# A change to a kernel

A Trainium2 kernel in Tile for eight cores. Each change is traced through the code before it is run; then its result is given, and at the end why.

## The inputs

From the reference program:

~~~python
D_MODEL = 1024
BATCH = 1
SEQ = 1024
DEPTH = 1
D_MIX = D_MODEL
DIFF_WIDTH = D_MIX // 2
DIFF_HEADS = 4
DIFF_QK_DIM = 64
DIFF_V_DIM = DIFF_WIDTH // DIFF_HEADS
NSA_WIDTH = D_MIX - DIFF_WIDTH
NSA_HEADS = 8
NSA_HEAD_DIM = NSA_WIDTH // NSA_HEADS
NSA_KV_HEADS = 2
NSA_GROUP = NSA_HEADS // NSA_KV_HEADS
CMP_BLOCK = 32
CMP_STRIDE = 16
CMP_HIDDEN = 256
SEL_BLOCK = 64
SEL_TOPK = 8
N_LOCAL_BLOCKS = 2
FORCE_BONUS = 1000.0
WINDOW = 512
Q_BLOCK = 128
SEL_Q_BLOCK = 32
RMS_EPS = 1e-6
NEG_BIG = -1e30
COL_DIFF_Q = DIFF_HEADS * 2 * DIFF_QK_DIM
COL_DIFF_K = DIFF_HEADS * 2 * DIFF_QK_DIM
COL_DIFF_V = DIFF_WIDTH
COL_DIFF_Z = DIFF_WIDTH
COL_NSA_Q = NSA_WIDTH
COL_NSA_KV = 6 * NSA_KV_HEADS * NSA_HEAD_DIM
COL_NSA_Z = NSA_WIDTH
COL_NSA_GATE = 3 * NSA_HEADS
IN_COLS = COL_DIFF_Q + COL_DIFF_K + COL_DIFF_V + COL_DIFF_Z + COL_NSA_Q + COL_NSA_KV + COL_NSA_Z + COL_NSA_GATE
kernel_name = 'hymba_diffattn_nsa_block'
_drawn_inputs = setup_float32
def setup_float32(seed: int = 0) -> dict:
    key = jax.random.key(0)
    ks = jax.random.split(key, 20)
    f32 = jnp.float32
    nrm = lambda k, shape, s: jax.random.normal(k, shape, f32) * s
    return {
        'x': nrm(ks[0], (BATCH, SEQ, D_MODEL), 1.0),
        'norm_g': 1.0 + nrm(ks[1], (DEPTH, D_MODEL), 0.02),
        'w_in': nrm(ks[2], (DEPTH, D_MODEL, IN_COLS), D_MODEL ** -0.5),
        'diff_q_norm_g': 1.0 + nrm(ks[3], (DEPTH, DIFF_QK_DIM), 0.02),
        'diff_k_norm_g': 1.0 + nrm(ks[4], (DEPTH, DIFF_QK_DIM), 0.02),
        'diff_lambda_q1': nrm(ks[5], (DEPTH, DIFF_QK_DIM), 0.1),
        'diff_lambda_k1': nrm(ks[6], (DEPTH, DIFF_QK_DIM), 0.1),
        'diff_lambda_q2': nrm(ks[7], (DEPTH, DIFF_QK_DIM), 0.1),
        'diff_lambda_k2': nrm(ks[8], (DEPTH, DIFF_QK_DIM), 0.1),
        'diff_subln_g': 1.0 + nrm(ks[9], (DEPTH, DIFF_V_DIM), 0.02),
        'nsa_q_norm_g': 1.0 + nrm(ks[10], (DEPTH, NSA_HEAD_DIM), 0.02),
        'nsa_k_norm_g': 1.0 + nrm(ks[11], (DEPTH, 3, NSA_HEAD_DIM), 0.02),
        'cmp_pos': nrm(ks[12], (DEPTH, 2, CMP_BLOCK, NSA_HEAD_DIM), 0.1),
        'cmp_w1': nrm(ks[13], (DEPTH, 2, CMP_BLOCK * NSA_HEAD_DIM, CMP_HIDDEN), (CMP_BLOCK * NSA_HEAD_DIM) ** -0.5),
        'cmp_b1': nrm(ks[14], (DEPTH, 2, CMP_HIDDEN), 0.01),
        'cmp_w2': nrm(ks[15], (DEPTH, 2, CMP_HIDDEN, NSA_HEAD_DIM), CMP_HIDDEN ** -0.5),
        'w_out': nrm(ks[16], (DEPTH, D_MIX, D_MODEL), D_MIX ** -0.5),
    }
def setup_float32(seed=0):
    import zlib
    import numpy as np
    out = dict(_drawn_inputs(seed))
    spreads = {}
    factors = {'norm_g': 3.926,
     'diff_q_norm_g': 7.458,
     'diff_k_norm_g': 8.0,
     'diff_lambda_q1': 200.0,
     'diff_lambda_q2': 2.972,
     'diff_lambda_k2': 4.558,
     'diff_subln_g': 23.568,
     'nsa_q_norm_g': 8.0,
     'nsa_k_norm_g': 8.0,
     'cmp_pos': 5.695,
     'cmp_b1': 36.641}
    for name, (base, spread) in spreads.items():
        noise = np.random.default_rng([zlib.crc32(name.encode()), seed]).standard_normal(out[name].shape)
        drawn = base * np.exp(spread * noise) if base else spread * noise
        out[name] = __import__('jax').numpy.asarray(drawn.astype(out[name].dtype))
    for name, factor in factors.items():
        out[name] = (out[name] * factor).astype(out[name].dtype)
    return out
def setup_inputs():
    return {k: jnp.asarray(v).astype(jnp.bfloat16) for k, v in setup_float32(0).items()}
~~~

## The kernel

This version passes the check below.

~~~python
import collections
import itertools
from contextlib import ExitStack
import numpy as np
import concourse.bass as bass
import concourse.tile as tile
from concourse import mybir
from concourse.kernels.custom_comms.operand import DstId, remote_transfer
from concourse.libnrt import PhysicalAddress, logical_to_physical_core_id
from concourse.replica_groups import get_dma_mask_from_physical
F16, BF16, F32 = mybir.dt.float16, mybir.dt.bfloat16, mybir.dt.float32
ACT = mybir.ActivationFunctionType
OP = mybir.AluOpType
AX = mybir.AxisListType
EPS = 1e-6
BIG = 32768.0
KA = 128
C_DQ, C_DK, C_DV, C_KSW, C_KCV, C_VSW, C_NQ, C_NZ, C_NG, C_DZ, C_END = (
    0, 256, 512, 768, 896, 1024, 1152, 1408, 1664, 1688, 1944)
T_ID, T_BIG, T_BD, T_C4, T_W4, T_CMP, T_END = 0, 128, 256, 384, 512, 640, 1144
M_W, M_C, M_D, M_END = 0, 128, 640, 1152
NEG = -1e30
def input_shard_spec():
    return {}
def _rows(b0, b1):
    while b0 < b1:
        n = min(b1 - b0, {0: 4, 1: 1, 2: 2, 3: 1}[b0 % 4])
        yield b0, b0 + n
        b0 += n
def _peer(arm, r):
    phys = logical_to_physical_core_id(arm.logical - arm.logical % 8 + r, arm.node_id_4)
    return PhysicalAddress.from_phys(phys, node_id=arm.node_id_4)
def _tables():
    i = np.arange(32)
    s16 = np.zeros((4, 128, T_END), np.float32)
    f32 = np.zeros((4, 128, 120), np.float32)
    msk = np.zeros((4, 128, M_END), np.float32)
    ktn = np.zeros((32, 1024), np.float32)
    posn = (4 * i[None, :] + np.arange(4)[:, None]).reshape(128)
    neg = lambda ok: np.where(ok, 0.0, -BIG)
    bd = np.zeros((128, 128)); bd[:64, :64] = 1; bd[64:, 64:] = 1
    tk = (128 * np.arange(8)[:, None] + posn[None, :]).reshape(1024)
    ktn[0:16] = 1000.0 * (tk[None, :] // 64 == np.arange(16)[:, None])
    ktn[16] = tk
    for j in range(4):
        qpos = 4 * i + j
        s16[j, :, T_ID:T_ID + 128] = np.eye(128)
        s16[j, :, T_BIG:T_BIG + 128] = BIG * np.eye(128)
        s16[j, :, T_BD:T_BD + 128] = bd
        s16[j, :, T_C4:T_C4 + 128] = np.tile(neg(posn[:, None] <= qpos[None, :]), (1, 4))
        s16[j, :, T_W4:T_W4 + 128] = np.tile(neg(posn[:, None] > qpos[None, :]), (1, 4))
        late = np.where(posn[None, :] <= qpos[:, None], 0.0, NEG)
        msk[j, :, M_W:M_W + 128] = np.tile(np.where(posn[None, :] > qpos[:, None], 0.0, NEG), (4, 1))
        msk[j, :, M_C + 384:M_C + 512] = np.tile(late, (4, 1))
        for b in range(4):
            msk[j, 32 * b:32 * b + 32, M_D + 128 * b:M_D + 128 * b + 128] = late
            msk[j, 32 * b:32 * b + 32, M_D + 128 * b + 128:] = NEG
        t = 128 * np.arange(8)[None, :] + qpos[:, None]
        ok = (16 * np.arange(63) + 31)[None, None, :] <= t[:, :, None]
        s16[j, :, T_CMP:T_CMP + 504] = np.broadcast_to(neg(ok)[None], (4, 32, 8, 63)).reshape(128, 504)
        f32[j, :, 0:32] = np.tile(np.eye(32), (4, 1))
        cs, ss = 16 * np.arange(63)[:, None], 64 * np.arange(16)[None, :]
        f32[j, :63, 32:48] = (cs < ss + 64) & (cs + 32 > ss)
        for T in range(2):
            tt = (128 * (4 * T + np.arange(4))[:, None] + qpos[None, :]).reshape(128)
            blk = tt // 64
            jb = np.arange(16)[None, :]
            valid = jb <= blk[:, None]
            forced = valid & ((jb == 0) | (jb >= blk[:, None] - 1))
            f32[j, :, 48 + 16 * T:64 + 16 * T] = valid
            f32[j, :, 80 + 16 * T:96 + 16 * T] = np.where(valid, 0.0, -1.0) + 1000.0 * forced
        f32[j, :, 112] = np.tile(qpos >= 31, 4)
    qn = np.zeros((2, 32, 8, 4, 32), np.float32)
    qd = np.zeros((2, 32, 4, 256), np.float32)
    for g in range(2):
        for h in range(4):
            qn[g, 16, :, h, :] = 2.0 ** -(4 * g + h + 1)
            qd[g, 16, h] = 2.0 ** (-2 * (2 * g + h // 2 + 1))
    h16 = np.float16
    pm = lambda a, dt: np.ascontiguousarray(a.transpose(1, 0, 2)).astype(dt)
    return (pm(s16, h16), pm(f32, np.float32), pm(msk, mybir.dt.np(BF16)), ktn.astype(h16),
            pm(qn.reshape(2, 32, 1024), h16), pm(qd.reshape(2, 32, 1024), h16))
def kernel(tc, ins, outs):
    nc = tc.nc
    t16, t32, tmk, tkn, tqn, tqd = [nc.inline_tensor(a, name=n) for a, n in zip(
        _tables(), ("ctab", "ftab", "mtab", "kntab", "qntab", "qdtab"))]
    x = ins["x"][0]
    w_in = ins["w_in"][0].rearrange("(dt p) c -> p dt c", p=128)
    w_out = ins["w_out"][0]
    out = outs[0][0]
    pid = nc.partition_id()
    jj = pid % 4
    gg = pid // 4
    MM = nc.tensor.matmul
    nc.scalar.preload_act_table_set("natural_log_exp_and_others")
    groups = [list(range(8))]
    with tc.sbuf_pool(name="cst", bufs=1) as cst, tc.sbuf_pool(name="wk", bufs=2) as wk, \
            ExitStack() as stk:
        ps = None
        def T(shape, dt, name):
            return cst.tile(shape, dt, name=name)
        def one_ps(dt=F32, name="one"):
            return ps.tile([128, 512 if dt == F32 else 1024], dt, name=name, tag="one")
        def sm_ps(dt=F32, name="sm"):
            return ps.tile([128, 512 if dt == F32 else 1024], dt, name=name, tag="one")
        def acc_ps(name="acc"):
            return ps.tile([128, 512], F32, name=name, tag="acc", bufs=3)
        sp, ac = nc.sync.dma_start, nc.scalar.dma_start
        ld = nc.gpsimd.dma_start
        xr = x.rearrange("(T q r) d -> q r T d", T=2, r=4)
        xb = T([128, 2, 1024], BF16, "xb")
        wt = cst.tile([128, 8, C_END], BF16, name="wt", tag="w")
        c16 = T([128, T_END], F16, "c16")
        c32 = T([128, 120], F32, "c32")
        cm16 = T([128, M_END], BF16, "cm16")
        pr = T([16, 128], BF16, "pr")
        pr2 = T([9, 128], BF16, "pr2")
        ac(c16[:, 0:T_C4], t16[:, 0, 0:T_C4])
        ac(pr[8:16, :], ins["norm_g"][0].rearrange("(t p) -> t p", p=128))
        posv = ins["cmp_pos"][0].rearrange("v (s r) d -> s r v d", r=4)
        ac(pr[0:8, :].rearrange("s (v d) -> s v d", v=2).unsqueeze(1), posv[:, bass.ds(jj, 1), :, :])
        for Th in range(2):
            sp(xb[:, Th:Th + 1, :], xr[:, bass.ds(jj, 1), Th, :])
        for k, ap in ((0, ins["diff_q_norm_g"][0:1]), (1, ins["diff_k_norm_g"][0:1]),
                      (2, ins["nsa_q_norm_g"][0:1]), (4, ins["nsa_k_norm_g"][0, 0:1])):
            for half in range(2):
                ld(pr2[k:k + 1, 64 * half:64 * half + 64], ap)
        ld(pr2[3:4, :].rearrange("o (v d) -> o v d", v=2), ins["nsa_k_norm_g"][0:1, 1:3])
        ld(pr2[5:9, :], ins["cmp_b1"][0].rearrange("v (h p) -> (v h) p", p=128))
        def wload(dst, n, off):
            sp(wt[:, :, dst:dst + n], w_in[:, :, bass.ds(off, n)])
        g64 = gg * 64
        wload(C_KCV, 64, 2560 + g64)
        wload(C_KCV + 64, 64, 2688 + g64)
        w1 = T([128, 8, 256], BF16, "w1")
        w1v = ins["cmp_w1"][0].rearrange("v (s r d) n -> v d r s n", s=8, r=4, d=64)
        for kv in range(2):
            sp(w1[64 * kv:64 * kv + 64].unsqueeze(1), w1v[kv][:, bass.ds(jj, 1), :, :])
        wload(C_KSW, 64, 2816 + g64)
        wload(C_KSW + 64, 64, 3072 + g64)
        wload(C_VSW, 64, 2944 + g64)
        wload(C_VSW + 64, 64, 3200 + g64)
        wload(C_DK, 256, 512 + gg * 256)
        wload(C_DV, 256, 1024 + gg * 256)
        wload(C_NQ, 256, 2048 + gg * 256)
        wload(C_DQ, 256, gg * 256)
        w2 = T([128, 2, 2, 64], BF16, "w2")
        kS, kW = T([128, 8, 4, 32], F16, "kS"), T([128, 8, 4, 32], F16, "kW")
        kD = T([128, 4, 8, 4, 32], F16, "kD")
        qS, qW = T([128, 8, 4, 32], F16, "qS"), T([128, 8, 4, 32], F16, "qW")
        qD = T([128, 4, 8, 32], F16, "qD")
        fl = lambda ap: ap.rearrange("p b h i -> p (b h i)")
        kSf, kWf = fl(kS[:]), fl(kW[:])
        kDf = kD[:].rearrange("p h b j i -> p h (b j i)")
        qDf = qD[:].rearrange("p h b i -> p h (b i)")
        sgb = T([128, 128], BF16, "sgb")
        lamv = T([128, 4, 64], BF16, "lamv")
        def late_loads(q):
            q(c16[:, T_C4:].unsqueeze(1), t16[:, bass.ds(jj, 1), T_C4:])
            q(cm16[:].unsqueeze(1), tmk[:, bass.ds(jj, 1), :])
            q(w2[:], ins["cmp_w2"][0].rearrange("v (h p) d -> p v h d", p=128))
            q(fl(qW[64:96]).unsqueeze(1), tqn[:, bass.ds(gg, 1), :])
            q(kWf[64:96, :], tkn[:, :])
            q(wt[:, :, C_NZ:C_NZ + 256], w_in[:, :, bass.ds(3328 + gg * 256, 256)])
            q(wt[:, :, C_NG:C_NG + 24], w_in[:, :, 3840:3864])
            for c in range(4):
                q(kDf[64:96, c, :], tkn[:, :])
            q(qD[64:96].rearrange("p h b i -> p (h b i)").unsqueeze(1), tqd[:, bass.ds(gg, 1), :])
            q(wt[:, :, C_DZ:C_DZ + 256], w_in[:, :, bass.ds(1536 + gg * 256, 256)])
            q(c32[:].unsqueeze(1), t32[:, bass.ds(jj, 1), :])
            q(fl(qS[64:96]).unsqueeze(1), tqn[:, bass.ds(gg, 1), :])
            q(kSf[64:96, :], tkn[:, :])
            q(sgb[:], ins["diff_subln_g"][0:1, :].to_broadcast([128, 128]))
            for k, n in enumerate(("diff_lambda_q1", "diff_lambda_k1", "diff_lambda_q2", "diff_lambda_k2")):
                q(lamv[:, k, :], ins[n][0:1, :].to_broadcast([128, 64]))
        epsb = T([128, 2], F32, "epsb")
        nc.vector.memset(epsb[:, 0:1], 64 * EPS)
        nc.vector.memset(epsb[:, 1:2], EPS)
        mC4, mW4 = c16[:, T_C4:T_C4 + 128], c16[:, T_W4:T_W4 + 128]
        mCmp = c16[:, T_CMP:T_CMP + 504]
        ident, bigI, bd64 = c16[:, T_ID:T_ID + 128], c16[:, T_BIG:T_BIG + 128], c16[:, T_BD:T_BD + 128]
        hs = T([128, 4, 64], F16, "hs")
        nc.gpsimd.memset(hs[:, :, 63:64], 0.0)
        e2v = T([128, 2, 2, 65], F16, "e2v")
        e3v = T([128, 2, 2, 129], F16, "e3v")
        nc.vector.memset(e2v[:, :, :, 64:65], 1.0)
        nc.vector.memset(e3v[:, :, :, 128:129], 1.0)
        nc.vector.memset(kDf[96:128, 0:2], 1.0)
        nc.gpsimd.memset(kWf[96:128, :], 1.0)
        nc.gpsimd.memset(fl(qW[96:128]), 0.0)
        nc.gpsimd.memset(kDf[96:128, 2], 1.0)
        nc.gpsimd.memset(kDf[96:128, 3], 1.0)
        nc.gpsimd.memset(qDf[96:128], 0.0)
        nc.gpsimd.memset(fl(qS[96:128]), 0.0)
        nc.gpsimd.memset(kSf[96:128, :], 1.0)
        EN = mybir.EngineType
        STT = nc.vector.scalar_tensor_tensor
        TT = nc.vector.tensor_tensor
        land1 = T([128, 4, 256], F16, "land1")
        land2 = T([128, 4, 256], F16, "land2")
        land3 = T([128, 4, 512], F16, "land3")
        vSW = T([128, 4, 2, 2, 65], F16, "vSW")
        vD = T([128, 4, 2, 2, 129], F16, "vD")
        recv = {n: T([128, w], F16, n) for n, w in (("r0", 512), ("rD1", 256), ("rN1", 256))}
        everys = [T([128, 8, 512], BF16, f"every{k}") for k in range(2)]
        cc = stk.enter_context(tc.collective(
            replica_groups=groups, sems=8,
            shared_outs=[t[:] for t in (land1, land2, land3, vSW, vD, *recv.values(), *everys)]))
        sems = iter(cc.sems)
        pre = ExitStack()
        ps = pre.enter_context(tc.psum_pool(name="pre", bufs=8))
        man = tc.manual_schedule(engines={EN.PE, EN.Activation, EN.DVE})
        man.__enter__()
        gvf = T([128, 16], F32, "gvf")
        gv2 = T([128, 12], F32, "gv2")
        gk = T([128, 4], F32, "gk")
        xT = T([128, 8, 2, 128], F16, "xT")
        ssq = T([128, 2], F32, "ssq")
        rx = T([128, 2], F32, "rx")
        tps = {}
        def xsq(b, dve=False):
            sq = wk.tile([128, 1024], F16, name="sq")
            if dve:
                nc.vector.tensor_tensor_reduce(sq[:], xb[:, b, :], xb[:, b, :], 1.0, 0.0, OP.mult, OP.add, ssq[:, b:b + 1])
            else:
                nc.scalar.activation(sq[:], xb[:, b, :], ACT.Square, accum_out=ssq[:, b:b + 1])
            nc.scalar.activation(rx[:, b:b + 1], ssq[:, b:b + 1], ACT.Ln, bias=epsb[:, 1:2], scale=1.0 / 1024)
            nc.scalar.activation(rx[:, b:b + 1], rx[:, b:b + 1], ACT.Exp, scale=-0.5)
        def xtp(b):
            xs = wk.tile([128, 1024], F16, name="xs")
            nc.vector.tensor_scalar(xs[:], xb[:, b, :], rx[:, b:b + 1], None, OP.mult)
            tp = tps[b] = one_ps(F16, "tp")
            for dt in range(8):
                nc.tensor.transpose(tp[:, dt * 128:dt * 128 + 128], xs[:, dt * 128:dt * 128 + 128], ident)
        def xev(b):
            TT(xT[:, :, b, :], tps[b][:].rearrange("p (t q) -> p t q", t=8),
               gvf[:, 8:16].unsqueeze(2).to_broadcast([128, 8, 128]), OP.mult)
        own = lambda dt: xT[:, dt].rearrange("p b q -> p (b q)")
        def proj(c0, n, rhs, pt=None, k0=0):
            pt = pt or one_ps()
            for k in range(k0, n // 256):
                for dt in range(8):
                    MM(pt[:, 256 * k:256 * k + 256], wt[:, dt, c0 + 128 * k:c0 + 128 * k + 128], rhs(dt), start=dt == 0, stop=dt == 7)
            return pt[:, :n]
        def vproj(c0, n):
            pt = one_ps()
            for t in range(2):
                for dt in range(8):
                    MM(pt[:, n * t:n * t + n], xT[:, dt, t, :], wt[:, dt, c0:c0 + n], start=dt == 0, stop=dt == 7)
            return pt[:, :2 * n]
        def square(pt, n):
            q2 = wk.tile([128, 512], BF16, name="q2")
            nc.scalar.activation(q2[:, :n], pt, ACT.Square)
            return q2
        def rstd(q2, n):
            s_ = one_ps(name="sp")
            MM(s_[:, :n], bd64, q2[:, :n], start=True, stop=True)
            rs = wk.tile([128, 512], F32, name="rs")
            nc.scalar.activation(rs[:, :n], s_[:, :n], ACT.Ln, bias=epsb[:, 0:1])
            nc.scalar.activation(rs[:, :n], rs[:, :n], ACT.Exp, scale=-0.5)
            return rs
        def sigmoid(e):
            nc.vector.tensor_scalar(e, e, 1e18, 1.0, OP.min, OP.add)
            nc.scalar.activation(e, e, ACT.Ln)
            nc.scalar.activation(e, e, ACT.Exp, scale=-1.0)
        def group_gather(land, mine, vland=None, vmine=None):
            sem = next(sems)
            for arm in tc.SwitchCoreId([EN.Pool], n=256):
                me = arm.logical % 8
                sends, vsends = [], []
                for k in range(4):
                    pa = _peer(arm, me - me % 4 + k)
                    reach = get_dma_mask_from_physical(arm.pa.phys, pa.phys)
                    engines = [e for e in range(16) if reach >> e & 1][4 * k:4 * k + 4]
                    to = [DstId(rid=pa.rid, pnc=pa.pnc)]
                    sends.append(remote_transfer(dst_ids=to, dma_engine_mask=sum(1 << e for e in engines),
                                                 remote_sem=sem.sem, src=mine, dst=land[:, me % 4, :]))
                    for b, e in enumerate(engines if vland is not None else ()):
                        r = 32 * (me % 4)
                        vsends.append(remote_transfer(
                            dst_ids=to, dma_engine_mask=1 << e, remote_sem=sem.sem,
                            src=vmine[32 * b:32 * b + 32].rearrange("p t h d -> p (t h d)"),
                            dst=vland[r:r + 32, b].rearrange("p t h d -> p (t h d)")))
                cc.remote_dma_fused(sends)
                if vsends:
                    cc.remote_dma_fused(vsends)
            if vland is None:
                cc.wait_inc(sem, 16, acquire=[land[:]])
            else:
                cc.wait_inc(sem, 32, acquire=[land[:], vland[:]])
        def gather_first(land, mine):
            sem = next(sems)
            for arm in tc.SwitchCoreId([EN.Pool], n=256):
                me = arm.logical % 8
                total = sum(bin(get_dma_mask_from_physical(_peer(arm, k).phys, _peer(arm, 0).phys)).count("1")
                            for k in range(8))
                pa = _peer(arm, 0)
                cc.remote_dma_fused([remote_transfer(
                    dst_ids=[DstId(rid=pa.rid, pnc=pa.pnc)],
                    dma_engine_mask=get_dma_mask_from_physical(arm.pa.phys, pa.phys),
                    remote_sem=sem.sem, src=mine, dst=land[:, me, :])])
                if me == 0:
                    cc.wait_inc(sem, total, acquire=[land[:]])
        xsq(0)
        xsq(1, True)
        warm = one_ps(name="warm")
        def warm_up(n):
            for _ in range(n):
                MM(warm[:, 0:384], ident, c16[:, 0:384], start=True, stop=True)
        warm_up(10)
        xtp(0)
        prp = one_ps(name="prp")
        MM(prp[:, 0:16], pr[:, :], ident[0:16, 0:16], start=True, stop=True)
        nc.vector.tensor_copy(gvf[:], prp[:, 0:16])
        warm_up(4)
        xtp(1)
        xev(0)
        TT(xT[:, 4:8, 1, :], tps[1][:, 512:1024].rearrange("p (t q) -> p t q", t=4),
           gvf[:, 12:16].unsqueeze(2).to_broadcast([128, 4, 128]), OP.mult)
        for dt in range(4):
            nc.scalar.activation(xT[:, dt, 1, :], tps[1][:, 128 * dt:128 * dt + 128], ACT.Copy, scale=gvf[:, 8 + dt:9 + dt])
        kvA, kvB = T([128, 256], F16, "kvA"), T([128, 256], F16, "kvB")
        warm_up(6)
        pt = proj(C_KCV, 256, own)
        for k, dst in enumerate((kvA, kvB)):
            TT(dst[:].rearrange("p (m s) -> p m s", s=4), pt.rearrange("p (m s) -> p m s", s=4),
               gvf[:, 4 * k:4 * k + 4].unsqueeze(1).to_broadcast([128, 64, 4]), OP.add)
        pk = proj(C_KSW, 256, own)
        q2k = square(pk, 256)
        hp_ = [one_ps(name="hps%d" % kv) for kv in range(2)]
        for ht in range(2):
            for s in range(8):
                src = kvA if s < 4 else kvB
                for kv in range(2):
                    sl = slice(64 * kv, 64 * kv + 64)
                    MM(hp_[kv][:, 64 * ht:64 * ht + 63], w1[sl, s, 128 * ht:128 * ht + 128],
                       src[sl, :].rearrange("p (m s) -> p s m", s=4)[:, s % 4, s // 4:s // 4 + 63],
                       start=s == 0, stop=s == 7)
        for kv in range(2):
            nc.vector.tensor_copy(hs[:, 2 * kv:2 * kv + 2, 0:63],
                                  hp_[kv][:, 0:128].rearrange("p (k m) -> p k m", k=2)[:, :, 0:63])
        group_gather(land1, hs[:].rearrange("p k m -> p (k m)"))
        pv = vproj(C_VSW, 128)
        prp = one_ps(name="prp")
        MM(prp[:, 0:9], pr2[:, :], ident[0:9, 0:9], start=True, stop=True)
        nc.vector.tensor_copy(gv2[:, 0:9], prp[:, 0:9])
        nc.vector.tensor_scalar(gk[:], gv2[:, 1:5], 8.0, None, OP.mult)
        e2k = T([128, 256], F16, "e2k")
        rsk = rstd(q2k, 256)
        STT(e2k[:], pk, gk[:, 2:3], rsk[:, :256], OP.mult, OP.mult)
        nc.vector.memset(c16[0:1, T_C4:T_C4 + 2], 0.0)
        nc.scalar.copy(e2v[:, :, :, 0:64], pv.rearrange("p (t h d) -> p t h d", t=2, h=2))
        group_gather(land2, e2k[:], vSW, e2v)
        late_loads(sp)
        pdk = proj(C_DK, 512, own)
        q2d = square(pdk, 512)
        pdv = vproj(C_DV, 256)
        e3k = T([128, 512], F16, "e3k")
        rsd = rstd(q2d, 512)
        STT(e3k[:], pdk, gk[:, 0:1], rsd[:], OP.mult, OP.mult)
        nc.scalar.copy(e3v[:, :, :, 0:128], pdv.rearrange("p (t h d) -> p t h d", t=2, h=2))
        group_gather(land3, e3k[:], vD, e3v)
        pnq = proj(C_NQ, 512, own)
        q2n = square(pnq, 512)
        hq = one_ps(name="hq")
        for j in range(4):
            MM(hq[:, 0:256], ident, land1[:, j, :], start=j == 0, stop=j == 3)
        u = T([128, 2, 256], F32, "u")
        TT(u[:, 0, :].rearrange("p (k m) -> p k m", k=4), hq[:, 0:256].rearrange("p (k m) -> p k m", k=4),
           gv2[:, 5:9].unsqueeze(2).to_broadcast([128, 4, 64]), OP.add)
        nc.scalar.activation(u[:, 1, :], u[:, 0, :], ACT.Exp, scale=-1.0)
        pdq_ = one_ps()
        proj(C_DQ, 256, own, pdq_)
        l2 = lambda sl: land2[sl].rearrange("p j (b i) -> p b j i", b=8)
        sigmoid(u[:, 1, :])
        rsn = rstd(q2n, 512)
        pdq = proj(C_DQ, 512, own, pdq_, 1)
        hT = T([128, 2, 2, 64], F16, "hT")
        TT(hT[:].rearrange("p a b m -> p (a b m)"), u[:, 0, :], u[:, 1, :], OP.mult)
        nc.vector.tensor_copy(kW[0:64], l2(slice(64, 128)))
        for h in range(4):
            sl, c0 = slice(64 * (h % 2), 64 * (h % 2) + 64), 256 * (h // 2)
            v = lambda a: a.rearrange("p (b i) -> p b i", i=32)
            STT(qS[0:64, :, h, :], v(pnq[sl, c0:c0 + 256]), gv2[sl, 2:3], v(rsn[sl, c0:c0 + 256]), OP.mult, OP.mult)
        q2q = square(pdq, 512)
        nc.vector.tensor_copy(qW[0:64], qS[0:64])
        later = collections.deque()
        zD = T([128, 2, 256], F32, "zD")
        zN = T([128, 2, 256], F32, "zN")
        gN = T([128, 2, 3, 4], F32, "gN")
        zst = {}
        def zproj(key, c0, n, t):
            pt = one_ps(name="zps")
            for dt in range(8):
                MM(pt[:, :n], xT[:, dt, t, :], wt[:, dt, c0:c0 + n], start=dt == 0, stop=dt == 7)
            th = wk.tile([128, 280], F32, name="th", bufs=4)
            zc = wk.tile([128, 256], F32, name="zc", bufs=4)
            nc.scalar.activation(th[:, :n], pt[:, :n], ACT.Exp, scale=-1.0)
            nc.scalar.copy(zc[:], pt[:, 0:256])
            zst[key] = zc, th
            return lambda: sigmoid(th[:, :n])
        def zfin_n(Th):
            zc, th = zst["n", Th]
            nc.gpsimd.tensor_tensor(zN[:, Th, :], th[:, 0:256], zc[:], OP.mult)
            nc.gpsimd.tensor_copy(gN[:, Th].unsqueeze(2),
                                  th[:, 256:280].rearrange("p (c g h) -> p c g h", c=3, g=2)[:, :, bass.ds(gg, 1), :])
        def zfin_d(Th):
            zc, th = zst["d", Th]
            zd = zD[:, Th, :].rearrange("p (h d) -> p h d", h=2)
            nc.gpsimd.tensor_tensor(zD[:, Th, :], th[:, 0:256], zc[:], OP.mult)
            nc.gpsimd.tensor_tensor(zd, zd, sgf[:].unsqueeze(1).to_broadcast([128, 2, 128]), OP.mult)
        def row_max(dst, lq, kf, tiles):
            for k, (o, e, m) in enumerate(tiles):
                n = 128 * (e - o)
                S = one_ps(name="S")
                MM(S[:, 0:n], lq, kf[0:KA, 128 * o:128 * e], start=True, stop=True)
                d = dst[:, k:k + 1]
                if m is None:
                    nc.vector.tensor_reduce(d, S[:, 0:n], AX.X, OP.max)
                else:
                    scr = wk.tile([128, 512], BF16, name="scr")
                    nc.vector.tensor_tensor_reduce(scr[:, 0:n], S[:, 0:n], cm16[:, m:m + n], 1.0, -3e38, OP.add, OP.max, d)
                yield
        nms = {n: T([128, 8, 2], F16, "nm" + n) for n in "wsd"}
        def max_row(name, Th, put):
            nm = nms[name][:, 4 * Th:4 * Th + 4]
            if Th:
                TT(nm[:, :, 0:1], nm[:, :, 0:1], nm[:, :, 1:2], OP.max)
            yield
            mr = one_ps(name="mr")
            for k in range(4):
                MM(mr[96:97, 128 * k:128 * k + 128], nm[:, k, 0:1], ident, start=True, stop=True)
            yield
            put(mr[96:97, :])
            yield
        def nsa_max(kf, qt, win, name, Th):
            for b in range(4 * Th, 4 * Th + 4):
                if b < 4:
                    tiles = [(0, b + 1, M_C + 384 - 128 * b)]
                elif win:
                    tiles = [(b - 4, b, M_W), (b, b + 1, M_C + 384)]
                else:
                    tiles = [(0, 4, None), (4, b + 1, M_C + 384 - 128 * (b - 4))]
                yield from row_max(nms[name][:, b], qt[0:KA, b].rearrange("p h i -> p (h i)"), kf, tiles)
            yield from max_row(name, Th, lambda r: nc.scalar.mul(
                qt[96:97, 4 * Th:4 * Th + 4].rearrange("p b h i -> p (b h i)"), r, -1.0))
        def diff_max(Th):
            for c in range(4):
                yield from row_max(nms["d"][:, 4 * Th + c], qDf[0:KA, c, 128 * Th:128 * Th + 128], kDf[:, c],
                                   [(0, 4, None), (4, 8, M_D)] if Th else [(0, 4, M_D)])
            yield from max_row("d", Th, lambda r: nc.scalar.mul(
                qDf[96:97, :, 128 * Th:128 * Th + 128], r.rearrange("p (h q) -> p h q", h=4), -1.0))
        def run(g):
            for _ in g:
                pass
        def flush():
            while later:
                later.popleft()()
        def weave(a, b, n=1):
            a, b = iter(a), iter(b)
            live = True
            while live:
                live = False
                for g, k in ((a, n), (b, 1)):
                    for _ in range(k):
                        if later:
                            later.popleft()()
                        if next(g, g) is not g:
                            live = True
        sg0 = zproj(("n", 0), C_NZ, 280, 0)
        kcp = one_ps(name="kcp")
        for ht in range(2):
            MM(kcp[0:64, 0:63], w2[:, 0, ht, :], hT[:, 0, ht, 0:63], start=ht == 0, stop=ht == 1)
        for ht in range(2):
            MM(kcp[0:63, 64:128], hT[:, 1, ht, 0:63], w2[:, 1, ht, :], start=ht == 0, stop=ht == 1)
        k2 = wk.tile([64, 64], BF16, name="k2")
        nc.scalar.activation(k2[:, 0:63], kcp[0:64, 0:63], ACT.Square)
        sg1 = zproj(("n", 1), C_NZ, 280, 1)
        sg0()
        ksp = one_ps(name="ksp")
        MM(ksp[0:64, 0:63], bd64[0:64, 0:64], k2[:, 0:63], start=True, stop=True)
        krs = wk.tile([64, 64], F32, name="krs")
        nc.scalar.activation(krs[:, 0:63], ksp[0:64, 0:63], ACT.Ln, bias=epsb[0:64, 0:1])
        nc.scalar.activation(krs[:, 0:63], krs[:, 0:63], ACT.Exp, scale=-0.5)
        kc = T([64, 64], F16, "kc")
        STT(kc[:, 0:63], kcp[0:64, 0:63], gk[0:64, 3:4], krs[:, 0:63], OP.mult, OP.mult)
        vc = T([64, 64], F16, "vc")
        nc.vector.tensor_copy(vc[0:63, :], kcp[0:63, 64:128])
        rsq = rstd(q2q, 512)
        w0 = nsa_max(kWf, qW, True, "w", 0)
        for _ in range(4):
            next(w0)
        for hd in range(2):
            for c in range(2):
                kcopy = nc.gpsimd.tensor_copy(
                    kD[0:64, 2 * hd + c], land3[64 * c:64 * c + 64, :, 256 * hd:256 * hd + 256].rearrange(
                        "p j (b i) -> p b j i", b=8))
        with tc.issue_after(kcopy.ins):
            nc.gpsimd.tensor_copy(kS[0:64], l2(slice(0, 64)))
        pc16 = T([128, 8, 63], F16, "pc16")
        sc = one_ps(name="sc")
        MM(sc[:, 0:504], bigI, mCmp, start=True, stop=True)
        for b in range(8):
            MM(sc[:, 63 * b:63 * b + 63], qS[0:64, b].rearrange("p h i -> p (h i)"), kc[:, 0:63],
               start=False, stop=True, skip_group_check=True)
        sc3 = sc[:, 0:504].rearrange("p (b c) -> p b c", b=8)
        sgd0 = zproj(("d", 0), C_DZ, 256, 0)
        cm = T([128, 8], F32, "cm")
        nc.vector.tensor_reduce(cm[:], sc3, AX.X, OP.max)
        pc = T([128, 8, 63], F32, "pc")
        TT(pc[:], sc3, cm[:].unsqueeze(2).to_broadcast([128, 8, 63]), OP.subtract)
        nc.scalar.activation(pc[:], pc[:], ACT.Exp)
        run(w0)
        for hd in range(2):
            for c in range(2):
                sl = slice(64 * c, 64 * c + 64)
                cs_ = slice(256 * hd, 256 * hd + 256)
                STT(qDf[0:64, 2 * hd + c], pdq[sl, cs_], gv2[sl, 0:1], rsq[sl, cs_], OP.mult, OP.mult)
        cs = T([128, 8], F32, "cs")
        nc.vector.tensor_reduce(cs[:], pc[:], AX.X, OP.add)
        nc.vector.reciprocal(cs[:], cs[:])
        TT(cs[:, 0:1], cs[:, 0:1], c32[:, 112:113], OP.mult)
        TT(pc[:], pc[:], cs[:].unsqueeze(2).to_broadcast([128, 8, 63]), OP.mult)
        nc.gpsimd.tensor_copy(pc16[:], pc[:])
        sg1()
        sgd1 = zproj(("d", 1), C_DZ, 256, 1)
        d0 = diff_max(0)
        for _ in range(4):
            next(d0)
        sgd0()
        run(d0)
        sgd1()
        pre.close()
        ps = stk.enter_context(tc.psum_pool(name="ps", bufs=5))
        woT = cst.tile([128, 8, C_END], BF16, name="woT", tag="w")
        sp(woT[:, :, 0:1024], w_out.rearrange("(k p) n -> p k n", p=128))
        xres = T([128, 2, 512], BF16, "xres")
        for Th in range(2):
            for nh in range(2):
                sp(xres[64 * nh:64 * nh + 64, Th, :], x[bass.ds(pid * 64 + 512 * Th, 64), 512 * nh:512 * nh + 512])
        ims = T([64, 256], F32, "ims")
        score = T([128, 2, 16], F32, "score")
        top = T([128, 2, 8], F32, "top")
        rep = T([128, 2, 16], F32, "rep")
        selb = T([128, 2, 16], F16, "selb")
        def selection():
            im = sm_ps(name="im")
            for b in range(8):
                MM(im[0:63, 32 * b:32 * b + 32], pc[:, b, :], c32[:, 0:32], start=True, stop=True)
            nc.vector.tensor_copy(ims[0:63, :], im[0:63, 0:256])
            yield
            ip = sm_ps(name="ip")
            for Th in range(2):
                MM(ip[:, 16 * Th:16 * Th + 16], ims[0:63, 128 * Th:128 * Th + 128], c32[0:63, 32:48], start=True, stop=True)
            fs = lambda t: t[:].rearrange("p t s -> p (t s)")
            TT(fs(score), ip[:, 0:32], c32[:, 48:80], OP.mult)
            TT(fs(score), fs(score), c32[:, 80:112], OP.add)
            for Th in range(2):
                nc.vector.max(top[:, Th, :], score[:, Th, :])
                nc.vector.match_replace(rep[:, Th, :], top[:, Th, :], score[:, Th, :], -5.0e4)
            nc.vector.tensor_scalar(fs(selb), fs(rep), -4.0e4, -30000.0, OP.is_gt, OP.mult)
            yield
            sp_ = sm_ps(F16, "selT")
            for Th in range(2):
                nc.tensor.transpose(sp_[0:16, 128 * Th:128 * Th + 128], selb[:, Th, :], ident)
            nc.vector.tensor_copy(
                qS[64:80], sp_[0:16, 0:256].rearrange("p (b i) -> p b i", i=32).unsqueeze(2).to_broadcast([16, 8, 4, 32]))
            yield
        lp = T([128, 2, 64], F32, "lp")
        TT(lp[:], lamv[:, 0::2, :], lamv[:, 1::2, :], OP.mult)
        sgf = T([128, 128], F32, "sgf")
        nc.vector.tensor_scalar(sgf[:], sgb[:], 0.8, None, OP.mult)
        ls = T([128, 4], F32, "ls")
        lam = T([128, 1], F32, "lam")
        def lambda_():
            nc.vector.tensor_reduce(ls[:, 0:2], lp[:], AX.X, OP.add)
            nc.scalar.activation(ls[:, 2:4], ls[:, 0:2], ACT.Exp)
            STT(lam[:], ls[:, 2:3], 0.8 - 0.6, ls[:, 3:4], OP.add, OP.subtract)
        onsa = T([128, 2, 256], F32, "onsa")
        pcT = T([64, 4, 8, 32], F16, "pcT")
        def o_cmp():
            tp = sm_ps(F16, "tp")
            for b in range(8):
                nc.tensor.transpose(tp[0:63, 128 * b:128 * b + 128], pc16[:, b, :], ident)
            nc.scalar.copy(pcT[0:63].rearrange("p h b i -> p b h i"), tp[0:63, :].rearrange("p (b h i) -> p b h i", b=8, h=4))
            yield
            pt = sm_ps(name="oc")
            for Th in range(2):
                for h in range(4):
                    MM(pt[:, 256 * Th + 64 * h:256 * Th + 64 * h + 64],
                       pcT[0:63, h, 4 * Th:4 * Th + 4, :].rearrange("p b i -> p (b i)"), vc[0:63, :], start=True, stop=True)
            def gate():
                for Th in range(2):
                    TT(onsa[:, Th, :].rearrange("p (h d) -> p h d", h=4),
                       pt[:, 256 * Th:256 * Th + 256].rearrange("p (h d) -> p h d", h=4),
                       gN[:, Th, 0, :].unsqueeze(2).to_broadcast([128, 4, 64]), OP.mult)
            later.append(gate)
            yield
        def pack(items):
            tiles, used, cur = [], 0, []
            for key, n in items:
                if used + n > 512:
                    tiles.append((used, cur))
                    used, cur = 0, []
                cur.append((key, used))
                used += n
            tiles.append((used, cur))
            return tiles
        def attend(Th, win, score, mix):
            items = []
            for kb in range(4 * Th + 4):
                lo, hi = max(kb, 4 * Th), min(kb + 5 if win else 8, 4 * Th + 4)
                items.append(((kb, lo, hi), (hi - lo) * 128))
            pend = []
            for used, its in pack(items):
                S = sm_ps(name="ST")
                P = wk.tile([128, 512], F16, name="P", bufs=6)
                first = True
                for (kb, lo, hi), off in its:
                    sv = S[:, off:off + (hi - lo) * 128].rearrange("p (h b i) -> p h b i", h=4, i=32)
                    for blk, m in ((kb, mC4), (kb + 4 if win else -1, mW4)):
                        if lo <= blk < hi:
                            MM(sv[:, :, blk - lo, :], bigI, m.rearrange("p (h i) -> p h i", h=4), start=first, stop=True,
                               skip_group_check=True)
                            first = False
                    score(sv, kb, lo, hi, first)
                    first = False
                nc.scalar.activation(P[:, 0:used], S[:, 0:used], ACT.Exp)
                pend.append((P, its))
                if len(pend) > 2:
                    P, its = pend.pop(0)
                    for (kb, lo, hi), off in its:
                        mix(P, off, kb, lo, hi)
                yield
            for P, its in pend:
                for (kb, lo, hi), off in its:
                    mix(P, off, kb, lo, hi)
                yield
        def nsa_out(kf, qt, br, win, name, Th, done):
            acc = acc_ps("o" + name)
            def score(sv, kb, lo, hi, first):
                MM(sv, kf[0:KA, 128 * kb:128 * kb + 128], qt[0:KA, lo:hi].rearrange("p b h i -> p h b i"),
                   start=first, stop=True, skip_group_check=True)
            def mix(P, off, kb, lo, hi):
                new = kb + 4 if win and kb > 0 else 99
                for l0, l1, st in ((lo, min(hi, new), kb == 0), (max(new, lo), hi, True)):
                    for m0, m1 in _rows(l0, l1):
                        for h in range(4):
                            c0 = off + 32 * ((hi - lo) * h + m0 - lo)
                            MM(acc[32 * (m0 - 4 * Th):32 * (m1 - 4 * Th), 65 * h:65 * h + 65],
                               P[:, c0:c0 + 32 * (m1 - m0)], vSW[:, kb % 4, kb // 4, br, :],
                               start=st and h == 0, stop=True, skip_group_check=True)
            yield from attend(Th, win, score, mix)
            later.append(lambda: done(acc))
        def combine(acc, Th):
            a = acc[:, 0:260].rearrange("p (h d) -> p h d", h=4)
            li = wk.tile([128, 4], F32, name="li")
            nc.vector.reciprocal(li[:].unsqueeze(2), a[:, :, 64:65])
            nc.vector.tensor_tensor(li[:], li[:], gN[:, Th, 2, :], OP.mult)
            tmp = wk.tile([128, 4, 64], F32, name="tmp")
            nc.vector.tensor_tensor(tmp[:], a[:, :, 0:64], li[:].unsqueeze(2).to_broadcast([128, 4, 64]), OP.mult)
            o = onsa[:, Th, :].rearrange("p (h d) -> p h d", h=4)
            TT(o, o, tmp[:], OP.add)
            nc.gpsimd.tensor_tensor(onsa[:, Th, :], onsa[:, Th, :], zN[:, Th, :], OP.mult)
        def finish(acc, Th, dst):
            a = acc[:, 0:260].rearrange("p (h d) -> p h d", h=4)
            li = wk.tile([128, 4], F32, name="li")
            nc.vector.reciprocal(li[:].unsqueeze(2), a[:, :, 64:65])
            tmp = wk.tile([128, 4, 64], F32, name="tmp")
            TT(tmp[:], a[:, :, 0:64], zN[:, Th, :].rearrange("p (h d) -> p h d", h=4), OP.mult)
            TT(li[:], li[:], gN[:, Th, 1, :], OP.mult)
            for h in range(4):
                STT(dst[:, 64 * h:64 * h + 64], tmp[:, h, :], li[:, h:h + 1], onsa[:, Th, 64 * h:64 * h + 64], OP.mult, OP.add)
        def diff_out(Th, od_out, done):
            accs = [acc_ps("oD%d" % hd) for hd in range(2)]
            def score(sv, kb, lo, hi, first):
                for c in range(4):
                    MM(sv[:, c], kDf[0:KA, c, 128 * kb:128 * kb + 128], qD[0:KA, c, lo:hi],
                       start=first and c == 0, stop=True, skip_group_check=True)
            def mix(P, off, kb, lo, hi):
                for hc in range(4):
                    hd, c = divmod(hc, 2)
                    for m0, m1 in _rows(lo, hi):
                        c0 = off + 32 * ((hi - lo) * hc + m0 - lo)
                        MM(accs[hd][32 * (m0 - 4 * Th):32 * (m1 - 4 * Th), 129 * c:129 * c + 129],
                           P[:, c0:c0 + 32 * (m1 - m0)], vD[:, kb % 4, kb // 4, hd, :],
                           start=kb == 0 and c == 0, stop=True, skip_group_check=True)
            yield from attend(Th, False, score, mix)
            a = [t[:, 0:258].rearrange("p (c d) -> p c d", c=2) for t in accs]
            li = wk.tile([128, 2, 2], F32, name="liD")
            od = wk.tile([128, 2, 128], F32, name="od")
            so = wk.tile([128, 4], F32, name="so")
            t1 = wk.tile([128, 2, 128], F32, name="t1")
            def inverse():
                for hd in range(2):
                    nc.vector.reciprocal(li[:, hd, :].unsqueeze(2), a[hd][:, :, 128:129])
                nc.vector.tensor_scalar(li[:, :, 1], li[:, :, 1], lam[:], None, OP.mult)
                for r in range(2):
                    nc.scalar.activation(t1[:, r, :], a[r][:, 1, 0:128], ACT.Copy, scale=li[:, r, 1:2])
            def difference():
                for r in range(2):
                    STT(od[:, r, :], a[r][:, 0, 0:128], li[:, r, 0:1], t1[:, r, :], OP.mult, OP.subtract)
                    t2 = wk.tile([128, 128], F32, name="t2")
                    nc.scalar.activation(t2[:], od[:, r, :], ACT.Square, accum_out=so[:, r:r + 1])
                nc.scalar.activation(so[:, 2:4], so[:, 0:2], ACT.Ln, bias=epsb[:, 1:2], scale=1.0 / 128)
                nc.scalar.activation(so[:, 2:4], so[:, 2:4], ACT.Exp, scale=-0.5)
            def norm():
                for r in range(2):
                    STT(od_out[:, 128 * r:128 * r + 128], od[:, r, :], so[:, 2 + r:3 + r],
                        zD[:, Th, 128 * r:128 * r + 128], OP.mult, OP.mult)
                done()
            later.extend((inverse, difference, norm))
        def exchange(src, name):
            r_ = recv[name]
            sem = next(sems)
            inc = cc.remote_dma_broadcast_einops(r_[:], src, remote_sem=sem, rearrange="R (S a) f -> S (R a) f")
            cc.wait_inc(sem, inc, acquire=[r_[:]])
        ov = out.rearrange("(t r q) d -> t q r d", t=2, r=8)
        o0 = T([128, 512], F16, "o0")
        oD1, oN1 = T([128, 256], F16, "oD1"), T([128, 256], F16, "oN1")
        pos = {}
        def out_part(Th, r, k0):
            if Th not in pos:
                pos[Th] = acc_ps("po")
            oT = wk.tile([128, 4, 16, 4], F16, name="oT", bufs=4)
            tp = sm_ps(F16, "tpo")
            for f in range(2):
                nc.tensor.transpose(tp[:, 128 * f:128 * f + 128], r[:, 128 * f:128 * f + 128], ident)
            for f, copy in enumerate((nc.vector.tensor_copy, nc.scalar.copy)):
                copy(oT[:, f::2].rearrange("p k a j -> p k j a"),
                                      tp[:, 128 * f:128 * f + 128].rearrange("p (g j a) -> p g j a", g=2, j=4))
            yield
            for k in range(4):
                for nh in range(2):
                    MM(pos[Th][64 * nh:64 * nh + 64, 0:512], oT[:, k].rearrange("p a j -> p (a j)"),
                       woT[:, k0 + k, 512 * nh:512 * nh + 512], start=k0 + k == 0, stop=True, skip_group_check=True)
                if k % 2:
                    yield
        def write(Th):
            res = T([128, 512], BF16, f"res{Th}")
            TT(res[:], pos[Th][:], xres[:, Th, :], OP.add)
            every = everys[Th]
            gather_first(every, res[:])
            with tc.If(pid == 0):
                for nh in range(2):
                    nc.sync.dma_start(ov[Th][:, :, 512 * nh:512 * nh + 512], every[64 * nh:64 * nh + 64])
        def fin_s0(acc):
            finish(acc, 0, o0[:, 256:512])
            exchange(o0[:], "r0")
        def fin_s1(acc):
            finish(acc, 1, oN1)
            exchange(oN1[:], "rN1")
        def out0():
            yield from out_part(0, recv["r0"][:, 0:256], 0)
            yield from out_part(0, recv["r0"][:, 256:512], 4)
            write(0)
            yield from out_part(1, recv["rD1"][:], 0)
        chain = itertools.chain
        lambda_()
        for Th in range(2):
            zfin_n(Th)
        for Th in range(2):
            zfin_d(Th)
        sel = selection()
        def step(g):
            next(g)
            yield
        done_max = set()
        def maxes(key, g):
            yield from g
            done_max.add(key)
        oc, w1m = o_cmp(), nsa_max(kWf, qW, True, "w", 1)
        side = chain(step(sel), step(oc), step(w1m), step(oc), step(w1m), step(sel), step(w1m), step(w1m), step(sel),
                     maxes("w1", w1m), maxes("s0", nsa_max(kSf, qS, False, "s", 0)), maxes("d1", diff_max(1)),
                     maxes("s1", nsa_max(kSf, qS, False, "s", 1)))
        def after(key, make):
            while key and key not in done_max:
                next(side)
            yield from make()
        main = chain(
            nsa_out(kWf, qW, 1, True, "w", 0, lambda a: combine(a, 0)),
            diff_out(0, o0, lambda: None),
            after("w1", lambda: nsa_out(kWf, qW, 1, True, "w", 1, lambda a: combine(a, 1))),
            after("s0", lambda: nsa_out(kSf, qS, 0, False, "s", 0, fin_s0)),
            after("d1", lambda: diff_out(1, oD1, lambda: exchange(oD1[:], "rD1"))))
        credit = 0.0
        for _ in main:
            if later:
                later.popleft()()
            credit += 1.35
            while credit >= 1:
                credit -= 1
                next(side, None)
        run(after("s1", lambda: iter(())))
        weave(nsa_out(kSf, qS, 0, False, "s", 1, fin_s1), out0())
        flush()
        run(out_part(1, recv["rN1"][:], 4))
        write(1)
        man.__exit__(None, None, None)
~~~

## The check

Each version is built for the chip and then run in the instruction-level simulator with its race detector on. The run must end, and the outputs must be finite and agree with the reference within bounds. A version can fail by a data race, a semaphore race, a deadlock, NaN or inf, wrong values, a read of memory that it has not written, or a refusal by the build. The simulator fills memory that was never written with NaN and refuses most reads of bytes that still belong to an earlier tile. Tile gives a tile its slot at its first write; tiles of one tag take their slots in the order in which the code first writes them, while other ready work may be reordered; a deadlock over slots is found when the kernel is built. The race detector takes semaphore waits and drains, with what follows from them, as order. Queue order serves between TensorE's matmuls and transposes, except in the row-tile case below; on another engine it does not order a compute instruction's write after an earlier compute instruction's read, whatever the distance. It also counts as data races, when nothing orders them, two engines on one PSUM bank and 32-partition quadrant, reads included; two matmuls from different row tiles of one tiling mode into one bank and quadrant; and two Pool instructions in which different Q7 cores both read or both write the same 16 partitions, the cores being counted from each operand's start partition. A wait on an engine's compute instruction covers its earlier compute instructions. Most reads of SBUF or PSUM bytes last written under another tensor's name are refused, padding included.

## Change 1, to the kernel above

~~~diff
--- before.py
+++ after.py
@@ -492,7 +492,7 @@
             next(w0)
         for hd in range(2):
             for c in range(2):
-                kcopy = nc.gpsimd.tensor_copy(
+                kcopy = (nc.gpsimd.tensor_copy if hd else nc.scalar.copy)(
                     kD[0:64, 2 * hd + c], land3[64 * c:64 * c + 64, :, 256 * hd:256 * hd + 256].rearrange(
                         "p j (b i) -> p b j i", b=8))
         with tc.issue_after(kcopy.ins):
@@ -506,29 +506,19 @@
         sc3 = sc[:, 0:504].rearrange("p (b c) -> p b c", b=8)
         sgd0 = zproj(("d", 0), C_DZ, 256, 0)
         cm = T([128, 8], F32, "cm")
-        nc.vector.tensor_reduce(cm[:], sc3, AX.X, OP.max)
-        pc = T([128, 8, 63], F32, "pc")
-        TT(pc[:], sc3, cm[:].unsqueeze(2).to_broadcast([128, 8, 63]), OP.subtract)
-        nc.scalar.activation(pc[:], pc[:], ACT.Exp)
+        nc.vector.tensor_reduce(cm[:], sc3, AX.X, OP.max, negate=True)
+        pc, cs = T([128, 8, 63], F32, "pc"), T([128, 8], F32, "cs")
+        for b in range(8):
+            nc.scalar.activation(pc[:, b, :], sc3[:, b, :], ACT.Exp, bias=cm[:, b:b + 1], accum_out=cs[:, b:b + 1])
+        sgd1 = zproj(("d", 1), C_DZ, 256, 1)
         run(w0)
         for hd in range(2):
             for c in range(2):
                 sl = slice(64 * c, 64 * c + 64)
                 cs_ = slice(256 * hd, 256 * hd + 256)
                 STT(qDf[0:64, 2 * hd + c], pdq[sl, cs_], gv2[sl, 0:1], rsq[sl, cs_], OP.mult, OP.mult)
-        cs = T([128, 8], F32, "cs")
-        nc.vector.tensor_reduce(cs[:], pc[:], AX.X, OP.add)
-        nc.vector.reciprocal(cs[:], cs[:])
-        TT(cs[:, 0:1], cs[:, 0:1], c32[:, 112:113], OP.mult)
-        TT(pc[:], pc[:], cs[:].unsqueeze(2).to_broadcast([128, 8, 63]), OP.mult)
-        nc.gpsimd.tensor_copy(pc16[:], pc[:])
         sg1()
-        sgd1 = zproj(("d", 1), C_DZ, 256, 1)
-        d0 = diff_max(0)
-        for _ in range(4):
-            next(d0)
         sgd0()
-        run(d0)
         sgd1()
         pre.close()
         ps = stk.enter_context(tc.psum_pool(name="ps", bufs=5))
@@ -544,6 +534,11 @@
         rep = T([128, 2, 16], F32, "rep")
         selb = T([128, 2, 16], F16, "selb")
         def selection():
+            nc.vector.reciprocal(cs[:], cs[:])
+            TT(cs[:, 0:1], cs[:, 0:1], c32[:, 112:113], OP.mult)
+            nc.gpsimd.tensor_tensor(pc[:], pc[:], cs[:].unsqueeze(2).to_broadcast([128, 8, 63]), OP.mult)
+            nc.gpsimd.tensor_copy(pc16[:], pc[:])
+            yield
             im = sm_ps(name="im")
             for b in range(8):
                 MM(im[0:63, 32 * b:32 * b + 32], pc[:, b, :], c32[:, 0:32], start=True, stop=True)
@@ -567,9 +562,9 @@
                 qS[64:80], sp_[0:16, 0:256].rearrange("p (b i) -> p b i", i=32).unsqueeze(2).to_broadcast([16, 8, 4, 32]))
             yield
         lp = T([128, 2, 64], F32, "lp")
-        TT(lp[:], lamv[:, 0::2, :], lamv[:, 1::2, :], OP.mult)
+        nc.gpsimd.tensor_tensor(lp[:], lamv[:, 0::2, :], lamv[:, 1::2, :], OP.mult)
         sgf = T([128, 128], F32, "sgf")
-        nc.vector.tensor_scalar(sgf[:], sgb[:], 0.8, None, OP.mult)
+        nc.gpsimd.tensor_scalar(sgf[:], sgb[:], 0.8, None, OP.mult)
         ls = T([128, 4], F32, "ls")
         lam = T([128, 1], F32, "lam")
         def lambda_():
@@ -756,7 +751,6 @@
             write(0)
             yield from out_part(1, recv["rD1"][:], 0)
         chain = itertools.chain
-        lambda_()
         for Th in range(2):
             zfin_n(Th)
         for Th in range(2):
@@ -765,12 +759,16 @@
         def step(g):
             next(g)
             yield
+        def ln():
+            lambda_()
+            yield
         done_max = set()
         def maxes(key, g):
             yield from g
             done_max.add(key)
-        oc, w1m = o_cmp(), nsa_max(kWf, qW, True, "w", 1)
-        side = chain(step(sel), step(oc), step(w1m), step(oc), step(w1m), step(sel), step(w1m), step(w1m), step(sel),
+        oc, d0, w1m = o_cmp(), diff_max(0), nsa_max(kWf, qW, True, "w", 1)
+        side = chain(step(d0), step(sel), step(d0), step(d0), step(sel), step(d0), step(oc), step(d0), step(oc), step(sel), maxes("d0", d0),
+                     step(w1m), step(w1m), step(sel), step(w1m), step(w1m), step(ln()),
                      maxes("w1", w1m), maxes("s0", nsa_max(kSf, qS, False, "s", 0)), maxes("d1", diff_max(1)),
                      maxes("s1", nsa_max(kSf, qS, False, "s", 1)))
         def after(key, make):
@@ -779,7 +777,7 @@
             yield from make()
         main = chain(
             nsa_out(kWf, qW, 1, True, "w", 0, lambda a: combine(a, 0)),
-            diff_out(0, o0, lambda: None),
+            after("d0", lambda: diff_out(0, o0, lambda: None)),
             after("w1", lambda: nsa_out(kWf, qW, 1, True, "w", 1, lambda a: combine(a, 1))),
             after("s0", lambda: nsa_out(kSf, qS, 0, False, "s", 0, fin_s0)),
             after("d1", lambda: diff_out(1, oD1, lambda: exchange(oD1[:], "rD1"))))
~~~

### Trace

1. The hunks, in order.
 - `kcopy`: the two `hd == 0` copies from `land3` into `kD[0:64]` go to ScalarE, the `hd == 1` ones stay on Pool.
 - Compressed softmax: `cm` becomes a negated max. Eight `activation` calls with `bias=cm` and `accum_out=cs` replace the subtract and the single Exp. `sgd1` (tag "one", `th`/`zc` slots) moves up. The `cs`/`pc`/`pc16` normalisation and `d0` leave the `pre` part.
 - `selection()` gains a first stage holding reciprocal, mask, Pool multiply and `pc16`, with a yield.
 - `lp` and `sgf` move to Pool.
 - `lambda_()` leaves its place and becomes the side step `ln()`.
 - `side` is rebuilt around `d0`, `sel`, `oc`, `w1m`, `ln`.
 - `main` wraps `diff_out(0, ...)` in `after("d0", ...)`.

2. `kcopy`. The loop ends at `hd=1, c=1`, so `kcopy.ins` is still a Pool instruction for `tc.issue_after`. For `c=1` the ScalarE copy reads partitions 64..127 and writes 0..63, SBUF to SBUF, one input, three free dims `[8,4,32]`. `land3` is under `acquire=[land[:], vland[:]]`, so its reader depends on the wait. Could ScalarE then block its own sends? `e3k` and `e3v` are produced earlier in program order, so the wait has no cycle through it.

3. Softmax. `sc3[:, b, :]` is [128,63] fp32 in PSUM, legal for ScalarE; `cm[:, b:b+1]` is an fp32 [128,1] bias. The Trainium skill's ScalarE page gives `func(scale * in + bias)` with a single rounding and an accumulator output, so row b yields exp(s − max), at most 1, and its sum. Fully masked rows sit near −2^30 and their max is there too, so the sum is at least 1. `cs` has each of its 8 columns written before the reciprocal. `ssq` uses `accum_out` the same way, without an earlier memset. The exponents are finite.

4. Slots in `pre`, 8 banks. Around the change the tiles are `pdq_`, four `S` from `w0`, `sc`, `zps` d0, `zps` d1, `mr`. Is any freed only by later work? `pdq_` lives until the `qDf` STTs, as before; `sc` ends at the eighth Exp, ahead of `zps` d1; the `S` tiles end at their reductions. One long-lived bank leaves seven, enough. `th` and `zc` have 4 buffers and exactly four `zproj` calls.

5. `d0` in the `ps` pool. `one_ps` looks up `ps` when called, so it takes the new pool's "one" tag with 5 banks; `acc` takes 3; the total is 8. `S` and `mr` are each consumed by the next reduction or `scalar.mul`. `qDf[0:64]` is written before `pre.close()`, and `run(w0)` still fills `qW[96:97]` before the windowed scores. That holds.

6. Moved producers. `lp`: Pool multiplies two bf16 SBUF views of `lamv`; `sgf`: Pool scales `sgb`, and `zfin_d` on Pool reads it later as a tracked tile. The multiply of `pc` by `cs` is in place over the same partitions, so each Q7 core keeps to its own 16. `pc16` follows from `pc` on the same partitions.

7. Stage counts. `selection()` now yields 4 times, and `side` holds four `step(sel)`: the first normalises, the second builds `im`, so `pc` is scaled before it. `pc16` is written before the first `step(oc)`. `diff_max(0)` yields 4 + 3 = 7: five steps, then two in `maxes("d0", d0)`.

8. Order of `main`, first generator, `nsa_out(..., "w", 0, ...)`. In `attend(0, True)` the items have sizes 512, 384, 256, 128; `pack` gives three tiles: 512, 384, 256+128. Yields: one after each tile is 3, with `pend` popped once at the third; two remain in `pend`, 2 more. Total 5, and only on the sixth `next(main)` does `later.append(lambda: done(acc))` run.

9. Side steps in those five trips with `credit += 1.35`: 1.35 gives 1 (0.35 left), 1.70 gives 1 (0.70), 2.05 gives 2 (0.05), 1.40 gives 1 (0.40), 1.75 gives 1 (0.75). Six steps: `d0`, `sel`, `d0`, `d0`, `sel`, `d0`. Neither `step(oc)` has run. In the old order `sel, oc, w1m, oc` the second `oc` was step 4, within the third trip.

10. The sixth `next(main)`: `nsa_out` resumes and appends `combine(acc, 0)`. The chain moves at once into `after("d0", ...)`, whose loop `while key and key not in done_max: next(side)` does not pop `later`. It runs `oc` (7), `d0` (8), `oc` (9), `sel` (10), then the `maxes` tail, and so on. Step 9 reaches `later.append(gate)`. Is `later` now [gate, combine]? No: combine was appended first, so it is [combine, gate], and `later.popleft()()` takes combine first.

11. What `combine` reads. `o = onsa[:, Th, :]...` then `TT(o, o, tmp[:], OP.add)`, with Th = 0. Who writes `onsa` before? Its lines are `T([128, 2, 256], F32, "onsa")`, the `gate` closure, `combine` itself, and reads in `finish`. No memset exists. Only `gate` gives the first write, and it comes one pop later. So the add reads 128 × 256 fp32 elements that nothing has written. DVE is under `manual_schedule`, and a read traced ahead of its writer has no earlier writer to depend on. Afterwards `gate` overwrites both halves of `onsa`, so the window branch of tile half 0 would be lost too.

12. Remaining places. `ln`: the `after` loop stops after step 13; `diff_out(0)` has 5 yields, credit 0.75 + 6.75 = 7.5, so steps 14 to 20 run, `ln` being step 18, ahead of the `inverse` appended after the fifth yield. `sel` stage 4 (step 15) precedes the "s" maxima. These close.

13. Weighing: the engine moves and the softmax rewrite hold. The queue inversion is fixed by Python tracing, hence the same on every schedule: `combine(acc, 0)` reads `onsa` before its first write. The forecast is a read of never-written memory; NaN or a lost branch would only be its consequence.

Verdict before the run: it reads memory that it has not written, or goes out of bounds (chance of passing: 4 in 100).

### Result

The version read memory that it had not written, or went out of bounds.

~~~text
concourse.bass_interp.WorkerFailure: Worker process crashed during simulation: 1 (exit code 1), 2 (exit code 1), 3 (exit code 1), 4 (exit code 1), 7 (exit code 1), 8 (exit code 1)
Worker 1 raised RuntimeError: Attempt to read data for sbuf tensor onsa_1923 (id: 98) accessed memory that's uninitialized
(The other workers' errors are in this exception's `raised`, and on stderr.)
~~~

## Trying a fix

Steps 8 to 11 found this fault. The tensor `onsa_1923` that worker 1 reports as uninitialized is `onsa`, read by `combine(acc, 0)`. Both `step(oc)` must be placed within the six side steps of the first window pass, with the first `step(sel)` still ahead of them.

~~~diff
--- before.py
+++ after.py
@@ -768,5 +768,5 @@
             done_max.add(key)
         oc, d0, w1m = o_cmp(), diff_max(0), nsa_max(kWf, qW, True, "w", 1)
-        side = chain(step(d0), step(sel), step(d0), step(d0), step(sel), step(d0), step(oc), step(d0), step(oc), step(sel), maxes("d0", d0),
+        side = chain(step(d0), step(sel), step(oc), step(d0), step(oc), step(d0), step(sel), step(d0), step(d0), step(sel), maxes("d0", d0),
                      step(w1m), step(w1m), step(sel), step(w1m), step(w1m), step(ln()),
                      maxes("w1", w1m), maxes("s0", nsa_max(kSf, qS, False, "s", 0)), maxes("d1", diff_max(1)),
~~~

The second `step(oc)` is now side step 5, run in the fourth trip; the fifth trip pops `gate` before the sixth `next(main)` appends `combine`. `pc16` is still written at step 2. The counts stay five, three and two, so `ln` remains step 18. One of the five "one" banks is held by `pt` only until trip five. The remaining risk is a race or slot fault that the crash hid. Chance of passing: 86 in 100.

The patched version passed the check.

The pass confirms that placing both `step(oc)` by side step 5 removes the uninitialized read; the patched version was not run on a chip. It cures the fault and undoes no part of the change; the second `step(sel)` moves from 5 to 7. "Both `step(oc)` must be placed" is too strong: calling `gate()` in `o_cmp` instead of `later.append(gate)` would trace it inside the `after` loop, ahead of the popped `combine`.

## Why change 1 failed

The deciding rule, that a version must not read memory it has not written, comes from the check; the inverted order comes from the code.

In the kernel before the change the second `step(oc)` was side step 4, in the third trip, so `gate` left the queue before `combine` entered it.

A chip would be harmed too (not run): the add takes stale SBUF bytes, then `gate` overwrites `onsa`, so the window branch for Th = 0 is lost.

The trace in hindsight. Steps 8 to 11 decided it, and they hold: the yields, the side steps, the queue order and the missing first write.

The message settles that uninitialised `onsa` is what stops the run. The lost window branch in step 11 is not run, since the simulator stops first. The patched version keeps the moved copies, the softmax rewrite and the Pool moves closed in steps 2 to 7, so the check accepts them.

To carry over. When steps of interleaved generators are reordered and a loop such as `after` advances one of them without draining a shared deferred queue, count the trips to find the order in which closures enter the queue. Then check that the closure giving a buffer its first write is popped before any that reads it.
